# A change to a kernel

A Trainium2 kernel in Tile for eight cores. Each change is traced through the code before it is run; then its result is given, and at the end why.

## The inputs

From the reference program:

~~~python
D_MODEL = 1024
BATCH = 1
SEQ = 2048
DEPTH = 1
CHUNK = 64
WINDOW = 128
WIN_CHUNKS = WINDOW // CHUNK
A_HEADS = 8
A_KV_HEADS = 2
A_HEAD_DIM = 64
A_GROUP = A_HEADS // A_KV_HEADS
A_WIDTH = A_HEADS * A_HEAD_DIM
A_KV_WIDTH = A_KV_HEADS * A_HEAD_DIM
B_HEADS = 4
B_KEY_DIM = 64
B_VAL_DIM = 128
B_QK_WIDTH = B_HEADS * B_KEY_DIM
B_WIDTH = B_HEADS * B_VAL_DIM
B_GATE_RANK = 16
B_GATE_NORM = 16.0
N_BRANCHES = 2
RMS_EPS = 1e-6
NEG_INF = -1e30
SPLIT_SIZES = (A_WIDTH, A_KV_WIDTH, A_KV_WIDTH, A_WIDTH,
               B_QK_WIDTH, B_QK_WIDTH, B_WIDTH, B_WIDTH,
               B_GATE_RANK, N_BRANCHES * D_MODEL)
D_IN = (A_WIDTH + 2 * A_KV_WIDTH + A_WIDTH + 2 * B_QK_WIDTH + 2 * B_WIDTH
        + B_GATE_RANK + N_BRANCHES * D_MODEL)
kernel_name = "hybrid_swa_sink_gla_adaln"
_drawn_inputs = setup_float32
def setup_float32(seed: int = 0) -> dict:
    key = jax.random.key(0)
    ks = jax.random.split(key, 14)
    f32 = jnp.float32
    x = jax.random.normal(ks[0], (BATCH, SEQ, D_MODEL), f32)
    c = jax.random.normal(ks[1], (BATCH, D_MODEL), f32)
    ada_w = jax.random.normal(ks[2], (DEPTH, D_MODEL, 3 * D_MODEL), f32) * (0.5 * D_MODEL ** -0.5)
    ada_b = jax.random.normal(ks[3], (DEPTH, 3 * D_MODEL), f32) * 0.02
    norm_g = 1.0 + 0.02 * jax.random.normal(ks[4], (DEPTH, D_MODEL), f32)
    w_in = jax.random.normal(ks[5], (DEPTH, D_MODEL, D_IN), f32) * (D_MODEL ** -0.5)
    w_alpha = jax.random.normal(ks[6], (DEPTH, B_GATE_RANK, B_QK_WIDTH), f32) * (B_GATE_RANK ** -0.5)
    b_alpha = jax.random.normal(ks[7], (DEPTH, B_QK_WIDTH), f32) * 0.1
    sinks = jax.random.normal(ks[8], (DEPTH, A_HEADS), f32) * 0.5
    head_norm_g = 1.0 + 0.02 * jax.random.normal(ks[9], (DEPTH, B_VAL_DIM), f32)
    w_branch_a = jax.random.normal(ks[10], (DEPTH, A_WIDTH, D_MODEL), f32) * (A_WIDTH ** -0.5)
    w_branch_b = jax.random.normal(ks[11], (DEPTH, B_WIDTH, D_MODEL), f32) * (B_WIDTH ** -0.5)
    w_out = jax.random.normal(ks[12], (DEPTH, D_MODEL, D_MODEL), f32) * (D_MODEL ** -0.5)
    final_norm_g = 1.0 + 0.02 * jax.random.normal(ks[13], (D_MODEL,), f32)
    return {"x": x, "c": c, "ada_w": ada_w, "ada_b": ada_b, "norm_g": norm_g,
            "w_in": w_in, "w_alpha": w_alpha, "b_alpha": b_alpha, "sinks": sinks,
            "head_norm_g": head_norm_g, "w_branch_a": w_branch_a, "w_branch_b": w_branch_b,
            "w_out": w_out, "final_norm_g": final_norm_g}
def setup_float32(seed=0):
    import zlib
    import numpy as np
    out = dict(_drawn_inputs(seed))
    spreads = {}
    factors = {'ada_b': 5.238,
     'norm_g': 8.0,
     'b_alpha': 8.0,
     'sinks': 8.0,
     'head_norm_g': 29.23,
     'final_norm_g': 7.645}
    for name, (base, spread) in spreads.items():
        noise = np.random.default_rng([zlib.crc32(name.encode()), seed]).standard_normal(out[name].shape)
        drawn = base * np.exp(spread * noise) if base else spread * noise
        out[name] = __import__('jax').numpy.asarray(drawn.astype(out[name].dtype))
    for name, factor in factors.items():
        out[name] = (out[name] * factor).astype(out[name].dtype)
    return out
def setup_inputs():
    return {k: jnp.asarray(v).astype(jnp.bfloat16) for k, v in setup_float32(0).items()}
~~~

## The kernel

This version passes the check below.

~~~python
from contextlib import ExitStack
import numpy as np
import ml_dtypes
import concourse.bass as bass
from concourse import mybir
from concourse.libnrt import (
    get_dma_mask_from_physical,
    logical_to_physical_core_id,
    PhysicalAddress,
)
BF = mybir.dt.bfloat16
F32 = mybir.dt.float32
F16 = mybir.dt.float16
ACT = mybir.ActivationFunctionType
OP = mybir.AluOpType
AX = mybir.AxisListType
ET = mybir.EngineType
GROUPS = [list(range(8))]
def input_shard_spec():
    return {
        "ada_w": (None, None, ("core_a", "core_b", "hbm")),
        "ada_b": (None, ("core_a", "core_b", "hbm")),
    }
def _consts():
    bf = ml_dtypes.bfloat16
    ident = np.eye(128, dtype=np.float32)
    s = np.arange(128)
    same = (s[:, None] // 64) == (s[None, :] // 64)
    tri = ((s[:, None] > s[None, :]) & same).astype(np.float32)
    ind = (s[:, None] // 64 == np.arange(2)[None, :]).astype(np.float32)
    ind = np.concatenate([ind, np.ones((128, 2), np.float32)], axis=1)
    c1 = np.concatenate([ident, tri, ind], axis=1).astype(bf)
    q = np.arange(64)
    k = np.arange(128)
    dist = np.abs(q[:, None] + 64 - k[None, :]).astype(np.float32)
    slope = np.zeros((2, 64, 2, 2, 64), np.float32)
    for sd in range(2):
        for g in range(2):
            for hh in range(2):
                slope[sd, q, g, hh, q] = -(2.0 ** (-(g * 4 + hh * 2 + sd + 1)))
    bias = np.concatenate([np.concatenate([dist, dist], axis=0), slope.reshape(128, 256)], axis=1).astype(bf)
    rk = np.zeros((8, 16), np.float32)
    for r in range(8):
        rk[r, :8] = (np.arange(8) < r)
        rk[r, 8] = 1e32 if r == 0 else 0.0
    fold = np.stack([(s[:, None] % n == s[None, :] % n) for n in (64, 32)], axis=1).astype(np.float32)
    return c1, bias, rk, fold.reshape(128, 256)
def kernel(tc, ins, outs):
    nc = tc.nc
    with tc.sbuf_pool(name="sb", bufs=1) as sb, tc.psum_pool(name="ps", bufs=4) as ps, \
            tc.tile_pool(name="dr", bufs=1, space=bass.MemoryType.DRAM) as dr:
        with tc.manual_schedule(engines={ET.PE, ET.Activation, ET.DVE, ET.SP}):
            _body(tc, nc, ins, outs, sb, ps, dr)
def _body(tc, nc, ins, outs, sb, ps, dr):
    x = ins["x"][0]
    out = outs[0][0]
    w_in = ins["w_in"][0].rearrange("(k p) n -> p k n", p=128)
    c1_np, bias_np, rk_np, fold_np = _consts()
    c1_d = nc.inline_tensor(c1_np, "c1_const")
    bias_d = nc.inline_tensor(bias_np, "bias_const")
    fold_d = nc.inline_tensor(fold_np, "fold_const")
    id16_d = nc.inline_tensor(np.eye(128, dtype=np.float16), "id16_const")
    rk_d = nc.inline_tensor(rk_np, "rk_const")
    def mm(name, shape=(128, 512), dt=F32):
        return ps.tile(list(shape), dt, tag="mm", name=name)
    def ax(name, shape=(128, 512), dt=F32):
        return ps.tile(list(shape), dt, tag="ax", name=name)
    SHARE = {"wG": "R0", "arr": "R0", "rbuf0": "R0", "wA": "R1", "rbuf1": "R1", "wGb": "R2", "rbuf2": "R2",
             "wQ": "R3", "rbuf3": "R3", "tz": "wB", "rbuf4": "gat", "tgb": "tg", "prT": "adaw",
             "rs0": "lab", "rs1": "lab2", "osq1": "ed", "osq0": "kd", "ysum": "xn", "m0": "pr"}
    def T(name, shape, dt=BF):
        return sb.tile(list(shape), dt, name=name, tag=SHARE.get(name, name))
    def after(inst, *names):
        for n in names:
            tc.add_manual_dep(inst.ins, n, mybir.DependencyInfo(mybir.DependencyClass.Sync, mybir.DependencyReason.DATA),
                              reason="keep the DMA queues short")
    nc.scalar.preload_act_table_set("natural_log_exp_and_others")
    adaw = T("adaw", [128, 8, 384])
    aw = ins["ada_w"][0].rearrange("(p k) n -> p k n", p=128)
    nc.sync.dma_start(out=adaw[:, 0:4, :], in_=aw[:, 0:4, :])
    cT = T("cT", [128, 8])
    nc.scalar.dma_start(out=cT[:], in_=ins["c"][0].rearrange("(p k) -> p k", p=128))
    adab = T("adab", [128, 3])
    nc.scalar.dma_start(out=adab[:], in_=ins["ada_b"][0].rearrange("(j p) -> p j", p=128))
    nc.scalar.dma_start(out=adaw[:, 4:8, :], in_=aw[:, 4:8, :])
    c1 = T("c1", [128, 260])
    ident = c1[:, 0:128]
    tri = c1[:, 128:256]
    ind = c1[:, 256:260]
    pid = nc.sync.partition_id()
    xt = T("xt", [128, 2, 1024])
    nc.sync.dma_start(out=xt[:, 0, :], in_=x[bass.ds(pid * 256, 128), :])
    nc.sync.dma_start(out=xt[:, 1, :], in_=x[bass.ds(pid * 256 + 128, 128), :])
    ng8 = T("ng8", [8, 128])
    nc.gpsimd.dma_start(out=ng8[:], in_=ins["norm_g"][0].rearrange("(k p) -> k p", p=128))
    wA = T("wA", [128, 8, 528])
    id16 = T("id16", [128, 128], F16)
    nc.sync.dma_start(out=id16[:], in_=id16_d[:])
    nc.sync.dma_start(out=c1[:], in_=c1_d[:])
    nc.sync.dma_start(out=wA[:, 0:2, 272:528], in_=w_in[:, 0:2, 1536:1792])
    ones = T("ones", [128, 128])
    nc.vector.memset(ones[:], 1.0)
    eps = T("eps", [128, 1], F32)
    nc.vector.memset(eps[:], 1e-6)
    one = T("one", [128, 1], F32)
    nc.vector.memset(one[:], 1.0)
    mhalf = T("mhalf", [128, 1], F32)
    nc.vector.memset(mhalf[:], -0.5)
    zaT = T("zaT", [17, 256])
    nc.vector.memset(zaT[:], 1.0)
    pidv = nc.vector.partition_id()
    pw = mm("pw", [128, 128])
    for i in range(33):
        nc.tensor.matmul(pw[:], ones[:], ones[:], start=True, stop=True)
    th = T("th", [128, 8])
    nc.scalar.activation(th[:], cT[:], ACT.Exp, scale=-1.0)
    cden = T("cden", [128, 8], F32)
    nc.vector.tensor_scalar(cden[:], th[:], 1.0, None, OP.add)
    nc.vector.reciprocal(cden[:], cden[:])
    cact = T("cact", [128, 8])
    nc.vector.tensor_tensor(cact[:], cT[:], cden[:], OP.mult)
    ssx = T("ssx", [128, 2, 3], F32)
    rsx = T("rsx", [128, 4], F32)
    junk = T("junk", [128, 1024])
    junk2 = T("junk2", [128, 1024])
    xn = T("xn", [128, 2, 1024], F16)
    def sumsq(t, n):
        src = xt[:, t, :]
        nc.vector.scalar_tensor_tensor(junk2[:, 0:n], src[:, 0:n], 1.0, src[:, 0:n], OP.mult, OP.mult,
                                       accum_out=ssx[:, 1, t:t + 1])
        nc.scalar.activation(junk[:, n:1024], src[:, n:1024], ACT.Square, accum_out=ssx[:, 0, t:t + 1])
    def sumadd(t):
        nc.vector.tensor_tensor(rsx[:, t:t + 1], ssx[:, 0, t:t + 1], ssx[:, 1, t:t + 1], OP.add)
    def rstd(t):
        nc.scalar.activation(rsx[:, t:t + 1], rsx[:, t:t + 1], ACT.Ln, scale=1.0 / 1024, bias=eps[:])
        nc.scalar.activation(rsx[:, t:t + 1], rsx[:, t:t + 1], ACT.Exp, scale=-0.5)
    def scale(t):
        nc.vector.tensor_scalar(xn[:, t, :], xt[:, t, :], rsx[:, t:t + 1], None, OP.mult)
    px = [[ax(f"px{t}{i}", [128, 5 - 2 * i, 128], F16) for i in range(2)] for t in range(2)]
    def pxk(t, k):
        return px[t][k // 5][:, k % 5, :]
    def xtr(t):
        for k in range(8):
            nc.tensor.transpose(pxk(t, k), xn[:, t, k * 128:(k + 1) * 128], id16[:])
    pm = mm("pm", [128, 3])
    for k in range(8):
        for j in range(3):
            nc.tensor.matmul(pm[:, j:j + 1], adaw[:, k, j * 128:(j + 1) * 128], cact[:, k:k + 1],
                             start=(k == 0 and j == 0), stop=(k == 7), skip_group_check=True)
    mrow = T("mrow", [128, 3], F32)
    mod_row = nc.vector.tensor_tensor(mrow[:], pm[:], adab[:], OP.add).ins.name
    mcol = T("mcol", [128, 8, 3], F32)
    hr = T("hr", [128, 128])
    early = ExitStack()
    cc = early.enter_context(tc.collective(replica_groups=GROUPS, shared_outs=[mcol[:], hr[:]], sems=2))
    inc = cc.remote_dma_broadcast_einops(mcol[:], mrow[:], remote_sem=cc.sems[0], repeat="R p f -> S p R f")
    cc.wait_inc(cc.sems[0], inc, acquire=[mcol[:]])
    sent = cc.last_trigger.ins.name
    pc = mm("pc", [128, 8], BF)
    ngc = T("ngc", [128, 8], F32)
    for i in range(30):
        nc.tensor.matmul(pw[:], ones[:], ones[:], start=True, stop=True)
    sumsq(0, 512)
    sumadd(0)
    rstd(0)
    nc.tensor.transpose(pc[:], ng8[:], ident[0:8, 0:8])
    sumsq(1, 640)
    scale(0)
    sumadd(1)
    rstd(1)
    nc.vector.tensor_copy(ngc[:], pc[:])
    xtr(0)
    loads = []
    def load(dst, src):
        d = nc.sync.dma_start(out=dst, in_=src)
        after(d, loads[-2].ins.name if len(loads) > 6 else sent if len(loads) > 2 else mod_row)
        loads.append(d)
    wB = T("wB", [128, 8, 512])
    wQ = T("wQ", [128, 8, 512])
    wG = T("wG", [128, 8, 512])
    wqb = T("wqb", [128, 8, 256])
    wGb = T("wGb", [128, 8, 512])
    wZ = [T(f"wZ{i}", [128, 8, 512]) for i in range(4)]
    wa = T("wa", [128, 4, 1024])
    wb = T("wb", [128, 4, 1024])
    wo = T("wo", [128, 8, 1024])
    load(wA[:, :, 256:272], w_in[:, :, 2816:2832])
    load(wA[:, 2:4, 272:528], w_in[:, 2:4, 1536:1792])
    load(wA[:, 4:8, 272:528], w_in[:, 4:8, 1536:1792])
    load(wA[:, :, 0:256], w_in[:, :, 512:768])
    load(wB[:, 0:4, :], w_in[:, 0:4, 1792:2304])
    load(wB[:, 4:8, :], w_in[:, 4:8, 1792:2304])
    walpha = T("walpha", [17, 256])
    rk = T("rk", [128, 16], F32)
    biasT = T("biasT", [128, 384])
    sk8 = T("sk8", [128, 8])
    folds = T("folds", [128, 2, 128], F32)
    fold = {64: folds[:, 0, :], 32: folds[:, 1, :]}
    ghead = T("ghead", [128, 1])
    fg = {n: T(f"fg{n}", [128, 8 * n]) for n in (64, 32)}
    for (d, s) in ((walpha[0:16, :], ins["w_alpha"][0]), (walpha[16:17, :], ins["b_alpha"][:, :]),
                   (rk[:], rk_d[bass.ds(pid, 1), :].to_broadcast([128, 16])),
                   (sk8[:], ins["sinks"][:, :].to_broadcast([128, 8])),
                   (biasT[:], bias_d[:])):
        nc.sync.dma_start(out=d, in_=s)
    load(wQ[:], w_in[:, :, 0:512])
    load(wG[:], w_in[:, :, 768:1280])
    for (d, s) in ((ghead[:], ins["head_norm_g"][0].rearrange("(p o) -> p o", o=1)),
                   (folds[:], fold_d[:].rearrange("p (a b) -> p a b", a=2))) + tuple(
                       (fg[n][b * n:(b + 1) * n, :],
                        ins["final_norm_g"][b * 8 * n:(b + 1) * 8 * n].rearrange("(o n) -> o n", o=1).to_broadcast([n, 8 * n]))
                       for n in (64, 32) for b in range(128 // n)):
        nc.sync.dma_start(out=d, in_=s)
    load(wqb[:], w_in[:, :, 1280:1536])
    load(wGb[:], w_in[:, :, 2304:2816])
    for i in range(2):
        load(wZ[i][:], w_in[:, :, 2832 + i * 512: 2832 + (i + 1) * 512])
    mflat = mcol[:].rearrange("p r j -> p (r j)")
    acol = T("acol", [128, 8], F32)
    nc.vector.scalar_tensor_tensor(acol[:], mflat[:, 8:16], 1.0, ngc[:], OP.add, OP.mult)
    hT = T("hT", [128, 8, 256])
    KS = (0, 5, 1, 6, 2, 3, 7, 4)
    def evac(t):
        for k in KS:
            dst, src = hT[:, k, t * 128:128 + t * 128], pxk(t, k)
            if k // 5:
                nc.scalar.activation(dst, src, ACT.Identity, scale=acol[:, k:k + 1], bias=mflat[:, k:k + 1])
            else:
                nc.vector.tensor_scalar(dst, src, acol[:, k:k + 1], mflat[:, k:k + 1], OP.mult, OP.add)
            if t == 0 and k == 0:
                scale(1)
    evac(0)
    def tok(t):
        return slice(t * 128, 128 + t * 128)
    kb = T("kb", [128, 2, 256])
    zab = T("zab", [128, 2, 16])
    vb = T("vb", [128, 2, 512])
    pA = [mm(f"pA{t}", [128, 272]) for t in range(2)]
    for t in range(2):
        for n, k in enumerate(KS):
            nc.tensor.matmul(pA[t][:], hT[:, k, tok(t)], wA[:, k, 256:528], start=(n == 0), stop=(n == 7))
            if t == 0 and n == 1:
                xtr(1)
                evac(1)
    for t in range(2):
        nc.scalar.copy(zab[:, t, :], pA[t][:, 0:16])
        nc.scalar.copy(kb[:, t, :], pA[t][:, 16:272])
    vo = T("vo", [128, 2, 128])
    ve = T("ve", [128, 2, 128])
    pV = mm("pV", [128, 2, 128])
    for t in range(2):
        for k in range(8):
            nc.tensor.matmul(pV[:, t, :], hT[:, k, tok(t)], wA[:, k, 128:256], start=(k == 0), stop=(k == 7))
    p = mm("pK", [128, 256])
    for k in range(8):
        nc.tensor.matmul(p[:], wA[:, k, 0:128], hT[:, k, :], start=(k == 0), stop=(k == 7))
    hx = T("hx", [128, 128])
    nc.vector.tensor_copy(hx[0:64, 64:128], pV[64:128, 1, 0:64])
    nc.vector.tensor_copy(hx[64:128, 64:128], pV[64:128, 1, 64:128])
    nc.vector.tensor_copy(hx[:, 0:64], p[:, 192:256])
    kn = T("kn", [128, 320])
    kx = T("kx", [128, 320])
    nc.scalar.copy(kn[:, 64:320], p[:])
    nc.vector.tensor_copy(vo[:], pV[:])
    nc.vector.tensor_copy(ve[64:128, :, :], pV[0:64, :, :])
    nc.vector.tensor_copy(ve[0:64, 1, :], pV[64:128, 0, :])
    for g in range(2):
        nc.vector.tensor_copy(kx[(1 - g) * 64:(2 - g) * 64, 64:320], kn[g * 64:(g + 1) * 64, 64:320])
    for arm in tc.SwitchCoreId([ET.Pool], n=128):
        r = arm.logical % 8
        src, dst = (logical_to_physical_core_id(arm.logical - r + (r + d) % 8, arm.node_id_4) for d in (7, 1))
        pa_ = PhysicalAddress.from_phys(dst, node_id=arm.node_id_4)
        cc.remote_dma(hr[:], hx[:], remote_sem=cc.sems[1], pid=pa_.pnc, routing_id=pa_.rid,
                      dma_engine_mask=get_dma_mask_from_physical(int(arm) % 128, dst))
        cc.wait_inc(cc.sems[1], bin(get_dma_mask_from_physical(src, int(arm) % 128)).count("1"), acquire=[hr[:]])
    early.close()
    nc.gpsimd.tensor_copy(kn[:, 0:64], hr[:, 0:64])
    for g in range(2):
        nc.gpsimd.tensor_copy(kx[(1 - g) * 64:(2 - g) * 64, 0:64], hr[g * 64:(g + 1) * 64, 0:64])
        nc.gpsimd.tensor_copy(ve[0:64, 0, g * 64:(g + 1) * 64], hr[g * 64:(g + 1) * 64, 64:128])
    gh8 = T("gh8", [128, 8])
    nc.vector.tensor_scalar(gh8[:], mflat[:, 16:24], 0.5, None, OP.mult)
    gdr = dr.tile([1024], BF, name="gdr")
    gbc = T("gbc", [128, 1024])
    nc.gpsimd.dma_start(out=gdr[:].rearrange("(b p) -> p b", p=128), in_=gh8[:])
    nc.gpsimd.dma_start(out=gbc[:], in_=gdr[:].rearrange("(o n) -> o n", o=1).to_broadcast([128, 1024]))
    pz = ax("pz", [16, 256], BF)
    pB = [mm(f"pB{t}") for t in range(2)]
    for half in range(2):
        for t in range(2):
            for k in range(half * 4, half * 4 + 4):
                nc.tensor.matmul(pB[t][:], hT[:, k, tok(t)], wB[:, k, :], start=(k == 0), stop=(k == 7))
            if half == 1:
                nc.scalar.copy(vb[:, t, :], pB[t][:])
            elif t == 1:
                for tt in range(2):
                    nc.tensor.transpose(pz[:, tt * 128:(tt + 1) * 128], zab[:, tt, :], ident)
                nc.vector.tensor_copy(zaT[0:16, :], pz[:])
    pl = ax("pl", [128, 2, 256])
    for t in range(2):
        nc.tensor.matmul(pl[:, t, :], zaT[:, t * 128:(t + 1) * 128], walpha[:], start=True, stop=True)
    lab = T("lab", [128, 2, 256], F32)
    nc.scalar.activation(lab[:], pl[:], ACT.Abs)
    nc.scalar.activation(lab[:], lab[:], ACT.Exp, scale=-1.0)
    nc.scalar.activation(lab[:], lab[:], ACT.Ln, bias=one[:])
    la = T("la", [128, 2, 256])
    nc.vector.scalar_tensor_tensor(la[:], pl[:], 0.0, lab[:], OP.min, OP.subtract)
    qa = T("qa", [128, 4, 4, 64])
    def qproj(jj):
        p = mm(f"pQ{jj}", [128, 2, 256])
        for j in range(2):
            for k in range(8):
                nc.tensor.matmul(p[:, j, :], wQ[:, k, (jj * 2 + j) * 128:(jj * 2 + j + 1) * 128], hT[:, k, :],
                                 start=(k == 0), stop=(k == 7))
        nc.scalar.activation(qa[:, :, jj * 2:jj * 2 + 2, :].rearrange("p c j q -> p j c q"),
                             p[:].rearrange("p j (c q) -> p j c q", c=4), ACT.Copy, scale=0.125)
    qproj(0)
    pe_ = ax("pe_", [128, 2, 256])
    for t in range(2):
        nc.tensor.matmul(pe_[:, t, :], tri, la[:, t, :], start=True, stop=True)
    ed = T("ed", [128, 2, 256])
    nc.scalar.activation(ed[:], pe_[:], ACT.Exp, scale=1.0 / 16)
    kd = T("kd", [128, 2, 256])
    nc.vector.tensor_tensor(kd[:], kb[:], ed[:], OP.mult)
    pd = ax("pd", [128, 2, 6])
    for g in range(2):
        for t in range(2):
            nc.tensor.matmul(pd[:, g, t * 2:t * 2 + 2], la[:, t, g * 128:(g + 1) * 128], ind[:, 0:2], start=True, stop=True)
        for t in range(2):
            nc.tensor.matmul(pd[:, g, 4:6], la[:, t, g * 128:(g + 1) * 128], ind[:, 2:4], start=(t == 0), stop=(t == 1))
    dec = T("dec", [128, 2, 6], F32)
    nc.scalar.activation(dec[:], pd[:], ACT.Exp, scale=1.0 / 16)
    sink = T("sink", [128, 4])
    for hh in range(2):
        r = slice(hh * 64, hh * 64 + 64)
        nc.vector.tensor_copy(sink[r, :].rearrange("p (s g) -> p g s", s=2),
                              sk8[r, :].rearrange("p (g j s) -> p g j s", g=2, j=2)[:, :, hh, :])
    dist = T("dist", [128, 4, 128])
    for c in range(4):
        nc.vector.tensor_copy(dist[:, c, :], biasT[:, 0:128])
    nc.vector.tensor_scalar(dist[:, 0, 0:64], biasT[:, 0:64], rk[:, 8:9], None, OP.add)
    qproj(1)
    sga = T("sga", [128, 4, 256])
    tg = T("tg", [128, 4, 256])
    sgb = T("sgb", [128, 4, 256])
    tgb = T("tgb", [128, 4, 256])
    def gatepair(w, s_, t_, jj, nm):
        p = mm(f"{nm}{jj}", [128, 2, 256])
        for j in range(2):
            for k in range(8):
                nc.tensor.matmul(p[:, j, :], w[:, k, (jj * 2 + j) * 128:(jj * 2 + j + 1) * 128],
                                 hT[:, k, :], start=(k == 0), stop=(k == 7))
        nc.scalar.activation(t_[:, jj * 2:jj * 2 + 2, :], p[:], ACT.Tanh, scale=0.5)
        nc.vector.scalar_tensor_tensor(s_[:, jj * 2:jj * 2 + 2, :], t_[:, jj * 2:jj * 2 + 2, :], 1.0, p[:], OP.add, OP.mult)
    pkv = [ax("pkv0", [128, 2, 2, 128]), ax("pkv1", [128, 2, 2, 128])]
    for t in range(2):
        for hf in range(2):
            r = slice(hf * 64, hf * 64 + 64)
            for h in range(4):
                nc.tensor.matmul(pkv[hf][(h % 2) * 64:(h % 2) * 64 + 64, t, h // 2, :],
                                 kd[r, t, h * 64:(h + 1) * 64], vb[r, t, h * 128:(h + 1) * 128],
                                 start=True, stop=True)
    kv = T("kv", [128, 4, 2, 128], F32)
    for hf in range(2):
        nc.scalar.copy(kv[:].rearrange("p (t h) g v -> p h t (g v)", h=2)[:, hf, :, :],
                       pkv[hf][:].rearrange("p t g v -> p t (g v)"))
    send = T("send", [128, 2, 130])
    U = T("U", [128, 2, 128], F32)
    for c in range(1, 4):
        for g in range(2):
            nc.vector.scalar_tensor_tensor(
                send[:, g, 0:128] if c == 3 else U[:, g, :], kv[:, 0, g, :] if c == 1 else U[:, g, :],
                dec[:, g, c:c + 1], kv[:, c, g, :], OP.mult, OP.add)
    packed = nc.vector.tensor_copy(send[:, :, 128:130], dec[:, :, 4:6]).ins.name
    gat = T("gat", [128, 8, 260])
    with tc.collective(replica_groups=GROUPS, shared_outs=[gat[:]], sems=1) as cc:
        inc = cc.remote_dma_broadcast_einops(
            gat[:], send[:].rearrange("p g v -> p (g v)"), remote_sem=cc.sems[0], repeat="R p f -> S p R f")
        cc.wait_inc(cc.sems[0], inc, acquire=[gat[:]])
    for (d, s_) in ((wZ[2], w_in[:, :, 3856:4368]), (wZ[3], w_in[:, :, 4368:4880]),
                    (wo, ins["w_out"][0].rearrange("(k p) n -> p k n", p=128)),
                    (wa, ins["w_branch_a"][0].rearrange("(j d) n -> d j n", d=128)),
                    (wb, ins["w_branch_b"][0].rearrange("(j d) n -> d j n", d=128))):
        load(d[:], s_)
        if d is wZ[2]:
            after(loads[-1], packed)
    xq = T("xq", [128, 2, 512])
    for q in range(2):
        for b in range(2):
            nc.gpsimd.tensor_copy(xq[b * 64:(b + 1) * 64, q, :], xt[q * 64:(q + 1) * 64, 0, b * 512:(b + 1) * 512])
    gatepair(wG, sga, tg, 0, "pGa")
    sc = [ax(f"sc{u}", [128, 4, 128]) for u in range(4)]
    for g in range(2):
        for sd in range(2):
            r = slice(sd * 64, sd * 64 + 64)
            nc.tensor.matmul(sc[sd * 2 + g][:], biasT[r, 128 + g * 128:256 + g * 128], dist[r, :, :], start=True, stop=False,
                             skip_group_check=True)
    for g in range(2):
        for c in range(4):
            for sd in range(2):
                r = slice(sd * 64, sd * 64 + 64)
                ksrc = kn if sd == g else kx
                nc.tensor.matmul(sc[sd * 2 + g][:, c, :], qa[r, c, g * 2:g * 2 + 2, :], ksrc[r, c * 64:c * 64 + 128],
                                 start=False, stop=True, skip_group_check=True)
    mx = T("mx", [128, 4, 4], F32)
    nm = T("nm", [128, 4, 4], F32)
    sm = T("sm", [128, 4, 4], F32)
    se = T("se", [128, 4, 4], F32)
    rd = T("rd", [128, 4, 4], F32)
    prn = T("pr", [128, 4, 4, 128])
    def softmax_max(u):
        nc.vector.tensor_reduce(mx[:, u, :], sc[u][:], AX.X, OP.max)
        nc.vector.tensor_scalar(nm[:, u, :], mx[:, u, :], sink[:, u:u + 1], -1.0, OP.max, OP.mult)
    def softmax_exp(u):
        for c in range(4):
            nc.scalar.activation(prn[:, u, c, :], sc[u][:, c, :], ACT.Exp, bias=nm[:, u, c:c + 1], accum_out=sm[:, u, c:c + 1])
        nc.scalar.activation(se[:, u, :], nm[:, u, :], ACT.Exp, bias=sink[:, u:u + 1])
    def scale_probs(a):
        nc.vector.tensor_tensor(rd[:, a:a + 2, :], sm[:, a:a + 2, :], se[:, a:a + 2, :], OP.add)
        nc.vector.reciprocal(rd[:, a:a + 2, :], rd[:, a:a + 2, :])
        for u in (a, a + 1):
            for c in range(4):
                if a == 0:
                    nc.vector.tensor_scalar(prn[:, u, c, :], prn[:, u, c, :], rd[:, u, c:c + 1], None, OP.mult)
                else:
                    nc.scalar.activation(prn[:, u, c, :], prn[:, u, c, :], ACT.Copy, scale=rd[:, u, c:c + 1])
    for u in range(4):
        softmax_max(u)
    softmax_exp(0)
    softmax_exp(1)
    gatepair(wG, sga, tg, 1, "pGa")
    scale_probs(0)
    softmax_exp(2)
    qb = T("qb", [128, 2, 256])
    p = mm("pQb", [128, 2, 256])
    for g in range(2):
        for k in range(8):
            nc.tensor.matmul(p[:, g, :], wqb[:, k, g * 128:(g + 1) * 128], hT[:, k, :], start=(k == 0), stop=(k == 7))
    nc.scalar.activation(qb[:], p[:], ACT.Copy, scale=0.125)
    softmax_exp(3)
    gv = gat[:].rearrange("p r (g v) -> p r g v", g=2)
    dm = T("dm", [128, 8, 2], F32)
    nc.vector.tensor_copy(dm[:], gv[:, :, :, 128])
    arr = T("arr", [128, 8, 2, 128], F32)
    nc.gpsimd.memset(arr[:, 0, :, :], 0.0)
    nc.gpsimd.tensor_copy(arr[:, 1, :, :], gv[:, 0, :, 0:128])
    def ranks(lo, hi):
        for r in range(lo, hi):
            for g in range(2):
                nc.vector.scalar_tensor_tensor(arr[:, r + 1, g, :], arr[:, r, g, :], dm[:, r, g:g + 1], gv[:, r, g, 0:128],
                                               OP.mult, OP.add)
    ranks(1, 3)
    scale_probs(2)
    ranks(3, 7)
    gatepair(wGb, sgb, tgb, 0, "pGb")
    gatepair(wGb, sgb, tgb, 1, "pGb")
    tz = T("tz", [128, 16, 256])
    def zm(b0, nb, o, n, mid=None, evac=True):
        p = mm(f"pZ{o}_{b0}", [128, nb, n])
        for j in range(nb):
            b = b0 + j
            if j == nb - 1 and mid is not None:
                mid()
            for k in range(8):
                nc.tensor.matmul(p[:, j, :], wZ[b // 4][:, k, b % 4 * 128:(b % 4 + 1) * 128], hT[:, k, o:o + n],
                                 start=(k == 0), stop=(k == 7))
        gate = lambda: nc.scalar.activation(tz[:, b0:b0 + nb, o:o + n], p[:], ACT.Tanh, scale=0.5)
        return gate() if evac else gate
    zm(0, 4, 0, 128)
    zm(4, 4, 0, 128)
    prT = T("prT", [128, 4, 4, 128])
    for u in range(4):
        p = ax(f"pT{u}", [128, 4, 128], BF)
        for c in range(4):
            nc.tensor.transpose(p[:, c, :], prn[:, u, c, :], ident)
        nc.vector.tensor_copy(prT[:, u, :, :], p[:])
    st = T("st", [128, 4, 2, 128], F32)
    stb = T("stb", [128, 4, 2, 128])
    for c in range(4):
        for g in range(2):
            prev = arr[:, bass.ds(pidv, 1), g, :].rearrange("p o v -> p (o v)") if c == 0 else st[:, c - 1, g, :]
            nc.vector.scalar_tensor_tensor(st[:, c, g, :], prev, dec[:, g, c:c + 1], kv[:, c, g, :], OP.mult, OP.add)
    zm(8, 4, 0, 128)
    ya = T("ya", [128, 4, 256])
    py = [ax("py0", [128, 4, 128]), ax("py1", [128, 4, 128])]
    for c in range(4):
        vw = vo if c % 2 else ve
        for g in range(2):
            for sd in range(2):
                pdst = py[c // 2][sd * 64:sd * 64 + 64, g * 2:g * 2 + 2, (c % 2) * 64:(c % 2) * 64 + 64]
                nc.tensor.matmul(pdst, vw[:, c // 2, g * 64:(g + 1) * 64], prT[:, sd * 2 + g, c, :],
                                 start=True, stop=True)
    for t in range(2):
        nc.vector.scalar_tensor_tensor(ya[:, :, t * 128:(t + 1) * 128], py[t][:], 0.5, sga[:, :, t * 128:(t + 1) * 128],
                                       OP.mult, OP.mult)
    for c in range(2):
        nc.scalar.copy(stb[:, c * 2:c * 2 + 2, :, :], st[:, c * 2:c * 2 + 2, :, :])
    zm(12, 4, 0, 128)
    po = [ax("po0", [128, 2, 256]), ax("po1", [128, 2, 256])]
    for c in range(4):
        for h in range(4):
            r = slice((h % 2) * 64, (h % 2) * 64 + 64)
            nc.tensor.matmul(po[h % 2][:, h // 2, c * 64:(c + 1) * 64], stb[r, c, h // 2, :],
                             qb[r, h // 2, c * 64:(c + 1) * 64], start=True, stop=True)
    osq = [T(f"osq{i}", [128, 2, 256]) for i in range(2)]
    for i in range(2):
        nc.scalar.activation(osq[i][:], po[i][:], ACT.Square)
    for k in range(8):
        (nc.gpsimd if k > 5 else nc.vector).tensor_tensor(wo[:, k, :], wo[:, k, :], gbc[:], OP.mult)
    gate_a = zm(0, 8, 128, 64, evac=False)
    pss = [ax(f"pss{i}", [128, 2, 256]) for i in range(2)]
    for i in range(2):
        nc.tensor.matmul(pss[i][:], ones[:], osq[i][:], start=True, stop=True)
    nc.scalar.preload_act_table_set("natural_log_exp_and_others")
    gh = T("gh", [128, 1], F32)
    nc.vector.tensor_scalar(gh[:], ghead[:], 0.5, None, OP.mult)
    yb = T("yb", [128, 4, 256])
    sgbv = sgb[:].rearrange("p (a b) n -> p a b n", b=2)
    ybv = yb[:].rearrange("p (a b) n -> p a b n", b=2)
    rss = [T(f"rs{i}", [128, 2, 256], F32) for i in range(2)]
    for i in range(2):
        nc.scalar.activation(rss[i][:], pss[i][:], ACT.Ln, scale=1.0 / 128, bias=eps[:])
        nc.scalar.activation(rss[i][:], rss[i][:], ACT.Exp, scale=-0.5)
    def headnorm(i):
        nc.vector.tensor_tensor(rss[i][:], rss[i][:], sgbv[:, :, i, :], OP.mult)
        nc.vector.scalar_tensor_tensor(ybv[:, :, i, :], po[i][:], gh[:], rss[i][:], OP.mult, OP.mult)
    gate_a()
    zm(8, 8, 128, 64)
    mg = T("mg", [128, 8, 256])
    m0 = T("m0", [128, 8, 256])
    def branch(w, y, b0, nb, o, n):
        p = mm(f"pb{o}_{b0}", [128, nb, n])
        for j in range(nb):
            for k in range(4):
                nc.tensor.matmul(p[:, j, :], w[:, k, (b0 + j) * 128:(b0 + j + 1) * 128], y[:, k, o:o + n],
                                 start=(k == 0), stop=(k == 3))
        return p
    def bra(b0, nb, o, n):
        p = branch(wa, ya, b0, nb, o, n)
        nc.vector.scalar_tensor_tensor(m0[:, b0:b0 + nb, o:o + n], tz[:, b0:b0 + nb, o:o + n], 1.0, p[:], OP.add, OP.mult)
    def brb(b0, nb, o, n):
        p = branch(wb, yb, b0, nb, o, n)
        m1 = sb.tile([128, nb, n], BF, name="m1", tag="m1", bufs=2)
        nc.vector.scalar_tensor_tensor(m1[:], tz[:, 8 + b0:8 + b0 + nb, o:o + n], 1.0, p[:], OP.add, OP.mult)
        nc.vector.tensor_tensor(mg[:, b0:b0 + nb, o:o + n], m0[:, b0:b0 + nb, o:o + n], m1[:], OP.add)
    passes = ((0, 64), (64, 64), (128, 64), (192, 32), (224, 32))
    fin = [T(f"fin{q}", [128, 8 * n]) for q, (_, n) in enumerate(passes)]
    rbuf = [T(f"rbuf{q}", [128, 7, 8 * n]) for q, (_, n) in enumerate(passes)]
    ssf = T("ssf", [128, 5], F32)
    rsf = T("rsf", [128, 5], F32)
    pos = [None] * 5
    ysum = T("ysum", [128, 2, 512], F32)
    def outproj(q, mid=None, at=4):
        o, n = passes[q]
        w = 8 * n
        pos[q] = ax(f"pO{q}", [128, w])
        if q > 1:
            for b in range(128 // n):
                nc.tensor.matmul(pos[q][b * n:(b + 1) * n, :], ident[:, o % 128:o % 128 + n], xt[:, o // 128, b * w:(b + 1) * w],
                                 start=True, stop=False, tile_position=(0, b * n))
        for k in range(8):
            if k == at and mid is not None:
                mid()
            for b in range(128 // n):
                nc.tensor.matmul(pos[q][b * n:(b + 1) * n, :], mg[:, k, o:o + n], wo[:, k, b * w:(b + 1) * w],
                                 start=(k == 0 and q < 2), stop=(k == 7), tile_position=(0, b * n))
        if q < 2:
            nc.vector.tensor_tensor(ysum[:, q, :], pos[q][:], xq[:, q, :], OP.add)
            pos[q] = ysum[:, q, :]
        nc.scalar.activation(junk[:, 0:w], pos[q][:], ACT.Square, scale=1.0 / 32, accum_out=ssf[:, q:q + 1])
    def rms(q):
        pp = mm(f"pp{q}", [128, 1])
        nc.tensor.matmul(pp[:], fold[passes[q][1]], ssf[:, q:q + 1], start=True, stop=True)
        if q < 3:
            nc.vector.tensor_scalar(rsf[:, q:q + 1], pp[:], 1e-6, None, OP.add)
            nc.gpsimd.tensor_tensor(rsf[:, q:q + 1], rsf[:, q:q + 1], mhalf[:], OP.pow)
        else:
            nc.scalar.activation(rsf[:, q:q + 1], pp[:], ACT.Ln, bias=eps[:])
            nc.scalar.activation(rsf[:, q:q + 1], rsf[:, q:q + 1], ACT.Exp, scale=-0.5)
    def finish(cc, q):
        o, n = passes[q]
        w = 8 * n
        nc.vector.scalar_tensor_tensor(fin[q][:], pos[q][:], rsf[:, q:q + 1], fg[n][:], OP.mult, OP.mult)
        engines = [ET.Pool, ET.SP] + ([ET.Activation] if q == 4 else [])
        for arm in tc.SwitchCoreId(engines, n=128):
            r = arm.logical % 8
            if r == 0:
                if q == 0:
                    cc.wait_entry_barrier(synchronizes=[])
                nc.gpsimd.dma_start(out=out[o:o + n, :].rearrange("t (c n) -> c t n", n=w), in_=fin[q][:])
                for qq in ((q,) if q < 3 else (3, 4) if q == 4 else ()):
                    oo, nn = passes[qq]
                    w = 8 * nn
                    tot = 0
                    for rr in range(1, 8):
                        src = logical_to_physical_core_id(arm.logical + rr, arm.node_id_4)
                        tot += bin(get_dma_mask_from_physical(src, int(arm) % 128)).count("1")
                    cc.wait_inc(cc.sems[qq], tot, acquire=[rbuf[qq][:]])
                    rows = out[:, :].rearrange("(r t) n -> t r n", r=8)[oo:oo + nn, 1:8, :]
                    for b in range(128 // nn):
                        (nc.gpsimd if qq == 4 and b % 2 else nc.sync if b < 2 else nc.scalar).dma_start(out=rows[:, :, b * w:(b + 1) * w], in_=rbuf[qq][b * nn:(b + 1) * nn, :, :])
            else:
                dst = logical_to_physical_core_id(arm.logical - r, arm.node_id_4)
                pa_ = PhysicalAddress.from_phys(dst, node_id=arm.node_id_4)
                cc.remote_dma(rbuf[q][:, r - 1, :], fin[q][:], remote_sem=cc.sems[q], pid=pa_.pnc, routing_id=pa_.rid,
                              dma_engine_mask=get_dma_mask_from_physical(int(arm) % 128, dst))
    with tc.collective(replica_groups=GROUPS, shared_outs=[b[:] for b in rbuf], sems=5) as cc:
        headnorm(0)
        bra(0, 4, 0, 128)
        headnorm(1)
        bra(4, 4, 0, 128)
        bra(0, 8, 128, 64)
        brb(0, 4, 0, 128)
        brb(4, 4, 0, 128)
        brb(0, 8, 128, 64)
        outproj(0)
        outproj(1, mid=lambda: rms(0), at=6)
        finish(cc, 0)
        outproj(2, mid=lambda: rms(1), at=6)
        finish(cc, 1)
        zm(0, 8, 192, 64, mid=lambda: rms(2))
        finish(cc, 2)
        bra(0, 8, 192, 64)
        zm(8, 5, 192, 64)
        brb(0, 5, 192, 64)
        zm(13, 3, 192, 64)
        brb(5, 3, 192, 64)
        nc.scalar.preload_act_table_set("natural_log_exp_and_others")
        outproj(3)
        outproj(4, mid=lambda: rms(3))
        finish(cc, 3)
        rms(4)
        finish(cc, 4)
~~~

## The check

Each version is built for the chip and then run in the instruction-level simulator with its race detector on. The run must end, and the outputs must be finite and agree with the reference within bounds. A version can fail by a data race, a semaphore race, a deadlock, NaN or inf, wrong values, a read of memory that it has not written, or a refusal by the build. The simulator fills memory that was never written with NaN and refuses most reads of bytes that still belong to an earlier tile. Tile gives a tile its slot at its first write; tiles of one tag take their slots in the order in which the code first writes them, while other ready work may be reordered; a deadlock over slots is found when the kernel is built.

## Change 1, to the kernel above

~~~diff
--- before.py
+++ after.py
@@ -43,8 +43,7 @@
     for r in range(8):
         rk[r, :8] = (np.arange(8) < r)
         rk[r, 8] = 1e32 if r == 0 else 0.0
-    fold = np.stack([(s[:, None] % n == s[None, :] % n) for n in (64, 32)], axis=1).astype(np.float32)
-    return c1, bias, rk, fold.reshape(128, 256)
+    return c1, bias, rk
 def kernel(tc, ins, outs):
     nc = tc.nc
     with tc.sbuf_pool(name="sb", bufs=1) as sb, tc.psum_pool(name="ps", bufs=4) as ps, \
@@ -55,10 +54,9 @@
     x = ins["x"][0]
     out = outs[0][0]
     w_in = ins["w_in"][0].rearrange("(k p) n -> p k n", p=128)
-    c1_np, bias_np, rk_np, fold_np = _consts()
+    c1_np, bias_np, rk_np = _consts()
     c1_d = nc.inline_tensor(c1_np, "c1_const")
     bias_d = nc.inline_tensor(bias_np, "bias_const")
-    fold_d = nc.inline_tensor(fold_np, "fold_const")
     id16_d = nc.inline_tensor(np.eye(128, dtype=np.float16), "id16_const")
     rk_d = nc.inline_tensor(rk_np, "rk_const")
     def mm(name, shape=(128, 512), dt=F32):
@@ -110,7 +108,7 @@
     nc.vector.memset(zaT[:], 1.0)
     pidv = nc.vector.partition_id()
     pw = mm("pw", [128, 128])
-    for i in range(33):
+    for i in range(38):
         nc.tensor.matmul(pw[:], ones[:], ones[:], start=True, stop=True)
     th = T("th", [128, 8])
     nc.scalar.activation(th[:], cT[:], ACT.Exp, scale=-1.0)
@@ -206,7 +204,7 @@
     load(wQ[:], w_in[:, :, 0:512])
     load(wG[:], w_in[:, :, 768:1280])
     for (d, s) in ((ghead[:], ins["head_norm_g"][0].rearrange("(p o) -> p o", o=1)),
-                   (folds[:], fold_d[:].rearrange("p (a b) -> p a b", a=2))) + tuple(
+                   ) + tuple(
                        (fg[n][b * n:(b + 1) * n, :],
                         ins["final_norm_g"][b * 8 * n:(b + 1) * 8 * n].rearrange("(o n) -> o n", o=1).to_broadcast([n, 8 * n]))
                        for n in (64, 32) for b in range(128 // n)):
@@ -261,11 +259,6 @@
     kn = T("kn", [128, 320])
     kx = T("kx", [128, 320])
     nc.scalar.copy(kn[:, 64:320], p[:])
-    nc.vector.tensor_copy(vo[:], pV[:])
-    nc.vector.tensor_copy(ve[64:128, :, :], pV[0:64, :, :])
-    nc.vector.tensor_copy(ve[0:64, 1, :], pV[64:128, 0, :])
-    for g in range(2):
-        nc.vector.tensor_copy(kx[(1 - g) * 64:(2 - g) * 64, 64:320], kn[g * 64:(g + 1) * 64, 64:320])
     for arm in tc.SwitchCoreId([ET.Pool], n=128):
         r = arm.logical % 8
         src, dst = (logical_to_physical_core_id(arm.logical - r + (r + d) % 8, arm.node_id_4) for d in (7, 1))
@@ -279,23 +272,31 @@
         nc.gpsimd.tensor_copy(kx[(1 - g) * 64:(2 - g) * 64, 0:64], hr[g * 64:(g + 1) * 64, 0:64])
         nc.gpsimd.tensor_copy(ve[0:64, 0, g * 64:(g + 1) * 64], hr[g * 64:(g + 1) * 64, 64:128])
     gh8 = T("gh8", [128, 8])
+    gsp = T("gsp", [128, 2, 128])
+    gT = T("gT", [128, 2, 128])
+    gbc = T("gbc", [128, 1024])
     nc.vector.tensor_scalar(gh8[:], mflat[:, 16:24], 0.5, None, OP.mult)
-    gdr = dr.tile([1024], BF, name="gdr")
-    gbc = T("gbc", [128, 1024])
-    nc.gpsimd.dma_start(out=gdr[:].rearrange("(b p) -> p b", p=128), in_=gh8[:])
-    nc.gpsimd.dma_start(out=gbc[:], in_=gdr[:].rearrange("(o n) -> o n", o=1).to_broadcast([128, 1024]))
+    nc.vector.memset(gsp[:], 0.0)
+    nc.vector.tensor_copy(gsp[:].rearrange("p a (g z) -> p a g z", g=4)[:, :, :, 0], gh8[:].rearrange("p (a g) -> p a g", a=2))
     pz = ax("pz", [16, 256], BF)
+    for tt in range(2):
+        nc.tensor.transpose(pz[:, tt * 128:(tt + 1) * 128], zab[:, tt, :], ident)
+    nc.vector.tensor_copy(zaT[0:16, :], pz[:])
+    pgt = ax("pgt", [128, 2, 128], BF)
+    for a in range(2):
+        nc.tensor.transpose(pgt[:, a, :], gsp[:, a, :], ident)
+    nc.vector.tensor_copy(vo[:], pV[:])
+    nc.vector.tensor_copy(ve[64:128, :, :], pV[0:64, :, :])
+    nc.vector.tensor_copy(ve[0:64, 1, :], pV[64:128, 0, :])
+    nc.vector.tensor_copy(gT[:], pgt[:])
+    for g in range(2):
+        nc.vector.tensor_copy(kx[(1 - g) * 64:(2 - g) * 64, 64:320], kn[g * 64:(g + 1) * 64, 64:320])
     pB = [mm(f"pB{t}") for t in range(2)]
-    for half in range(2):
+    def vproj(half):
         for t in range(2):
             for k in range(half * 4, half * 4 + 4):
                 nc.tensor.matmul(pB[t][:], hT[:, k, tok(t)], wB[:, k, :], start=(k == 0), stop=(k == 7))
-            if half == 1:
-                nc.scalar.copy(vb[:, t, :], pB[t][:])
-            elif t == 1:
-                for tt in range(2):
-                    nc.tensor.transpose(pz[:, tt * 128:(tt + 1) * 128], zab[:, tt, :], ident)
-                nc.vector.tensor_copy(zaT[0:16, :], pz[:])
+    vproj(0)
     pl = ax("pl", [128, 2, 256])
     for t in range(2):
         nc.tensor.matmul(pl[:, t, :], zaT[:, t * 128:(t + 1) * 128], walpha[:], start=True, stop=True)
@@ -305,6 +306,15 @@
     nc.scalar.activation(lab[:], lab[:], ACT.Ln, bias=one[:])
     la = T("la", [128, 2, 256])
     nc.vector.scalar_tensor_tensor(la[:], pl[:], 0.0, lab[:], OP.min, OP.subtract)
+    vproj(1)
+    for t in range(2):
+        nc.scalar.copy(vb[:, t, :], pB[t][:])
+    for h in range(2):
+        pg = ax(f"pgb{h}", [128, 2, 2, 128])
+        for g in range(2):
+            r = slice((h * 2 + g) * 32, (h * 2 + g) * 32 + 1)
+            nc.tensor.matmul(pg[:, g, :, :], ones[r, :], gT[r, :, :], start=True, stop=True)
+        nc.scalar.copy(gbc[:].rearrange("p (a g n) -> p g a n", a=2, g=4)[:, h * 2:h * 2 + 2, :, :], pg[:])
     qa = T("qa", [128, 4, 4, 64])
     def qproj(jj):
         p = mm(f"pQ{jj}", [128, 2, 256])
@@ -384,6 +394,11 @@
         load(d[:], s_)
         if d is wZ[2]:
             after(loads[-1], packed)
+    for n in (64, 32):
+        for b in range(128 // n):
+            r = slice(b * n, (b + 1) * n)
+            nc.gpsimd.tensor_copy(fold[n][r, :].rearrange("p (a j) -> p a j", j=n),
+                                  ident[r, r].unsqueeze(1).to_broadcast([n, 128 // n, n]))
     xq = T("xq", [128, 2, 512])
     for q in range(2):
         for b in range(2):
@@ -506,7 +521,7 @@
     for i in range(2):
         nc.scalar.activation(osq[i][:], po[i][:], ACT.Square)
     for k in range(8):
-        (nc.gpsimd if k > 5 else nc.vector).tensor_tensor(wo[:, k, :], wo[:, k, :], gbc[:], OP.mult)
+        (nc.gpsimd if k > 4 else nc.vector).tensor_tensor(wo[:, k, :], wo[:, k, :], gbc[:], OP.mult)
     gate_a = zm(0, 8, 128, 64, evac=False)
     pss = [ax(f"pss{i}", [128, 2, 256]) for i in range(2)]
     for i in range(2):
~~~

### Trace

1. Hunks in order.
 - `_consts` and its caller drop `fold_np` and `fold_d`.
 - The first warm-up loop on `pw` goes from 33 to 38 matmuls.
 - The DMA that filled `folds` goes.
 - The `vo`, `ve` and `kx` copies move below the halo exchange, after the new transposes.
 - The DRAM bounce `gdr` and its two DMAs go. New SBUF tiles are `gsp` and `gT`; a new `ax` tile is `pgt`; the `pz` transposes move before `pB`.
 - `vproj(0)`, `pl`, `la`, `vproj(1)` and the `vb` copies are re-sequenced.
 - New `ax` tiles `pgb0` and `pgb1` get one-row matmuls, and ScalarE copies them into `gbc`.
 - GpSimd builds `folds` from `ident`.
 - GpSimd scales `wo` for k = 5, 6, 7 instead of 6, 7.

2. Does `folds` get every byte before `rms` reads it? For n=64, b=0,1 writes partitions 0–63 and 64–127. For n=32, b=0..3 writes four blocks of 32. The destination is viewed as [n, 128/n, n] and the source is `ident[r, r]` repeated 128/n times. Partition b·n+i, column a·n+j gets 1 exactly when i=j, which is the old test `s % n == s % n`. The last trip, n=32 and b=3, reads `ident[96:128, 96:128]`, all inside `c1`. Both operands are in SBUF, so GpSimd may run it. The only reader, `nc.tensor.matmul(pp[:], fold[...], ...)`, comes far later, and Tile tracks the dependency. No gap remains.

3. Are the values put into `gbc` right? `gh8[p, a*4+g]` goes to `gsp[p, a, 32g]`, since z = 128/4 = 32; the memset supplies the other columns. The transpose gives `pgt[32g, a, p] = gh8[p, a*4+g]`, and `gT` keeps it. For h=0, g=0, r is row 0; h=0, g=1 is row 32; h=1, g=0 is row 64; the last trip is row 96. The ones row broadcasts it: `pg[:, g, a, n] = gh8[n, a*4+h*2+g]`. The destination view `p (a g n) -> p g a n`, sliced `h*2:h*2+2`, holds column (a·4+h·2+g)·128+n. Block a·4+h·2+g of the gate row lands where the DRAM bounce put it, so the arithmetic agrees.

4. Could the moved reads lose their source or a slot? `pV` and `pK` are `mm` tiles. In first-write order the late `mm` tiles are pA0, pA1, pV, pK, pB0, pB1; with four slots, pB0 and pB1 replace pA0 and pA1, whose readers are the `zab` and `kb` copies issued earlier. `pV` still holds its slot while `vo` and `ve` are copied. `kx[..., 64:320]` follows the ACT write of `kn[:, 64:320]`, and the halo copies touch only columns 0:64. Scores read `kx` much later, so this closes on disjoint columns and on the tracked dependency.

5. Can the new order wait in a ring? PE runs pV, pK, the pz transposes, the pgt transposes, pB half 0, pl, pB half 1, pgb0, pgb1, qproj. The pz transposes need `zab` from ACT, which needs pA. The pgt transposes need `gsp` from DVE, which needs `gh8`, from the modulation broadcast already needed by `acol`. DVE then copies `zaT`, `vo`, `ve`, `gT`. The `ax` order is pz, pgt, pl, pgb0, pgb1: pgb1 takes pz's slot, released by the `zaT` copy, and pe_ takes pgt's, released by the `gT` copy. Both copies precede any DVE wait on those matmuls, so no cycle appears.

6. Is pB's accumulation safe across the interruption? Half 0 runs k=0..3, and half 1 runs k=4..7 with start only at k=0. `pl` and the transposes use other tiles, hence other banks, so no zero region overlaps pB0 or pB1.

7. Space: `gsp` and `gT` add 512 bytes each per partition. Summing the printed tags, padded to 32 bytes, gives about 202144 before and 203168 after, against about 212992 usable. It fits by more than 9 KiB.

8. Are the four one-row matmuls safe in PSUM? `pg = ax(f"pgb{h}", [128, 2, 2, 128])` is 512 fp32, exactly one 2 KiB bank. In h=0, g=0 uses `ones[0:1, :]` and `gT[0:1]`, so its row tile starts at row 0; g=1 uses `ones[32:33, :]`, row tile 32. Their outputs are columns 0–255 and 256–511 of the same bank on all 128 partitions. In h=1 the row tiles are 64 and 96, again sharing one bank. The Trainium skill's TensorE page takes the row tile from the operand's start partition and lets matmuls of distinct row groups run together, starts about 4 ns apart, while each streams 256 columns. The streams therefore overlap.

9. Does disjointness of columns, or queue order, close that? The Trainium skill's PSUM page says different row tiles may not access one bank at the same time and that software must synchronise them; two such writes into one bank × quadrant raise a collision. Disjoint columns do not help, because the bank is the unit. Program order keeps starts and ends in order but not apart. Tile gives two TensorE instructions queue order only, which does not suffice across row tiles. Nothing stands between g=0 and g=1: the only following instruction is the copy `nc.scalar.copy(gbc..., pg[:])`, after both.

10. Do the older row-split matmuls share a bank this way? `sc[sd * 2 + g]` has its own tile per `sd`, `pkv[hf]` per `hf`, and `po[h % 2]` per row half. Those rows never meet in one bank, whereas `pg` mixes two.

11. The remaining edits: five more `pw` matmuls repeat a start=True write of one tile. Moving k=5 of `wo` to GpSimd leaves each k with one writer and all operands in SBUF. The removed DMAs take along Tile-made waits for `folds`, `gdr` and `gbc`, and new writers exist for `folds` and `gbc`.

12. Weighing: values, slots, space and the `folds` rebuild all hold. The remaining fault is the pair of matmuls into each `pgb` bank from row tiles 0 and 32, then 64 and 96, with nothing ordering them. It depends on the pair overlapping, but back-to-back issue makes that the normal case. The forecast is a PSUM bank conflict, first in `pgb0`.

Verdict before the run: it fails with a data race (chance of passing: 24 in 100).

### Result

The version failed with a data race.

~~~text
concourse.bass_interp.WorkerRaceCondition: Worker process crashed during simulation: 1 (exit code 1), 2 (exit code 1), 3 (exit code 1), 4 (exit code 1), 5 (exit code 1), 6 (exit code 1), 7 (exit code 1), 8 (exit code 1)
Worker 1 raised bass_rust.PsumBankConflict: PSUM bank conflict (core 0): PE WRITE(pgb0_722) and the earlier PE WRITE(pgb0_722) both use PSUM bank 6, partitions 0-31, and nothing orders them: the earlier instruction is PE instruction #344 and engine PE is only synchronized with PE instructions through #306. PSUM collision: two Tensor Engine matmuls from different row tiles (stationary operands at SBUF partitions 0 and 32, tiling mode 32x128) write the same PSUM bank quadrant (partitions 0-127 and 0-127) without ordering. The PE array runs different row tiles of one tiling mode concurrently; on  [cut]
Prior Instruction I-723 :  PE Matmult wait:S[DVE_88]>=38 out=[dt.float32@pgb0_722_set:[[512, 128], [1, 256]]] in=[dt.bfloat16@gT_675_set:[[256, 1], [1, 256]], dt.bfloat16@ones_125_set:[[128, 1], [1, 128]]] start_tensor_calc=True stop_tensor_calc=True tile_size=(32, 128) tile_position=(0, 0) ldweights=False  layer=timed_kernel
Current Instruction I-724 :  PE Matmult out=[dt.float32@pgb0_722_set+256:[[512, 128], [1, 256]]] in=[dt.bfloat16@gT_675_set+8192:[[256, 1], [1, 256]], dt.bfloat16@ones_125_set+4096:[[128, 1], [1, 128]]] start_tensor_calc=True stop_tensor_calc=True tile_size=(32, 128) tile_position=(32, 0) ldweights=False  update:S[PE_88]+=2 layer=timed_kernel
Prior Instruction Traceback:
File "kernel.py", line 52, in kernel
_body(tc, nc, ins, outs, sb, ps, dr)
File "kernel.py", line 316, in _body
nc.tensor.matmul(pg[:, g, :, :], ones[r, :], gT[r, :, :], start=True, stop=True)
~~~

## Trying a fix

Steps 8 and 9 found this fault. The message names it in `pgb0`: PE instructions I-723 and I-724, stationary operands at partitions 0 and 32, both write bank 6 unordered. `pgb1` repeats it with rows 64 and 96. Each row tile needs its own PSUM tile.

~~~diff
--- before.py
+++ after.py
@@ -310,10 +310,9 @@
     for t in range(2):
         nc.scalar.copy(vb[:, t, :], pB[t][:])
-    for h in range(2):
-        pg = ax(f"pgb{h}", [128, 2, 2, 128])
-        for g in range(2):
-            r = slice((h * 2 + g) * 32, (h * 2 + g) * 32 + 1)
-            nc.tensor.matmul(pg[:, g, :, :], ones[r, :], gT[r, :, :], start=True, stop=True)
-        nc.scalar.copy(gbc[:].rearrange("p (a g n) -> p g a n", a=2, g=4)[:, h * 2:h * 2 + 2, :, :], pg[:])
+    for h in range(4):
+        pg = ax(f"pgb{h}", [128, 2, 128])
+        r = slice(h * 32, h * 32 + 1)
+        nc.tensor.matmul(pg[:], ones[r, :], gT[r, :, :], start=True, stop=True)
+        nc.scalar.copy(gbc[:].rearrange("p (a g n) -> p g a n", a=2, g=4)[:, h, :, :], pg[:])
     qa = T("qa", [128, 4, 4, 64])
     def qproj(jj):
~~~

Four live `ax` tiles occupy four banks, so no two row tiles meet unordered. Two more tiles enter the four-slot sequence: `pgb1`, `pgb2` and `pgb3` follow the readers of `pz`, `pgt` and `pl`, all issued earlier; `pe_` follows the `pgb0` copy. No ring appears and PSUM stays at eight banks. Column block a·4+h still receives gate row 32h. A later fault hidden by the first collision is the main remaining risk. Chance of passing: 86 in 100.

The patched version passed the check.

The pass confirms that separate PSUM tiles end the conflict, and the slot sequence builds and runs without deadlock; the patched version was not run on a chip. It cures the fault: the four matmuls stay unordered, but in different banks. The price is four smaller ScalarE copies instead of two, and `pe_` now waits for the `pgb0` copy. `sc`, `pkv` and `po` already split by row tile, so no other place needs mending.

## Why change 1 failed

The deciding rule is in the Trainium skill's PSUM page: different row tiles may not access one bank at the same time, and software must order them. Before the change `gbc` came by DMA, without matmuls. A chip would be harmed: the same page measures error 1004 for such writes at four or more fp32 columns per matmul, and these have 256.

The trace in hindsight. The forecast was right. Step 8 decided it, and step 9 closed off the two apparent defences. Step 7's sum recounts to 202144 and 203168 bytes, leaving about 9,600 below about 212,800. Step 12's doubt about overlap is settled for the detector, which asks only for ordering. The failing run stopped there, so it settled neither the `gbc` values of step 3 nor the `folds` rebuild of step 2; the patched version keeps both and passes, within the check's bounds.

To carry over. When a broadcast is rewritten as small-K matmuls from operands starting at partitions 0, 32, 64 and 96, check that no two of those row tiles write one PSUM bank without a wait between them: disjoint columns and PE queue order do not separate them.
